# A change to a kernel

A Trainium2 kernel in raw Bass. Each change is traced through the code before it is run; then its result is given, and at the end why.

## The inputs

From the reference program:

~~~python
D_MODEL = 1024
BATCH = 1
SEQ = 512
DEPTH = 1
SB_HEADS = 16
SB_HEAD_DIM = 64
SB_WIDTH = SB_HEADS * SB_HEAD_DIM
RET_HEADS = 4
RET_QK_DIM = 256
RET_V_DIM = 2 * RET_QK_DIM
RET_QK_WIDTH = RET_HEADS * RET_QK_DIM
RET_V_WIDTH = RET_HEADS * RET_V_DIM
N_BRANCH = 2
BLOCK = 128
D_FF = -(-8 * D_MODEL // (3 * 256)) * 256
ROPE_BASE = 10000.0
EPS = 1e-6
N_MOD = 6
IN_SPLITS = (SB_WIDTH, 2 * SB_WIDTH, 3 * SB_WIDTH,
             3 * SB_WIDTH + RET_QK_WIDTH,
             3 * SB_WIDTH + 2 * RET_QK_WIDTH,
             3 * SB_WIDTH + 2 * RET_QK_WIDTH + RET_V_WIDTH,
             3 * SB_WIDTH + 2 * RET_QK_WIDTH + 2 * RET_V_WIDTH)
IN_WIDTH = 3 * SB_WIDTH + 2 * RET_QK_WIDTH + 2 * RET_V_WIDTH + N_BRANCH * D_MODEL
MEM_LEN = 256
MIX_WIDTH = D_MODEL
GDN_HEADS = 4
GDN_HEAD_DIM = 128
GDN_WIDTH = GDN_HEADS * GDN_HEAD_DIM
CFM_WIDTH = MIX_WIDTH - GDN_WIDTH
GDN_SHORT_CONV = 4
CHUNK = 64
CFM_KERNEL = 31
XATTN_HEADS = 4
D_FF_2 = 2816
FFN_CONV = 3
def setup_inputs(seed=0):
    out = dict(first_inputs(seed))
    for name, value in second_inputs(seed + 1).items():
        if name != "x":
            out[name + "_2"] = value
    return out
def setup_inputs(seed=0):
    import zlib
    import numpy as np
    out = dict(_drawn_inputs(seed))
    spreads = {}
    factors = {'g_norm1': 3.233,
     'b_branch': 8.0,
     'g_norm2': 3.221,
     'cfm_ln_b_2': 4.643,
     'ffn_conv_b_2': 3.966,
     'cfm_dw_b_2': 2.728}
    for name, (base, spread) in spreads.items():
        noise = np.random.default_rng([zlib.crc32(name.encode()), seed]).standard_normal(out[name].shape)
        drawn = base * np.exp(spread * noise) if base else spread * noise
        out[name] = jnp.asarray(drawn.astype(out[name].dtype))
    for name, factor in factors.items():
        out[name] = (out[name] * factor).astype(out[name].dtype)
    return out
~~~

## The kernel

This version passes the check below. Parts that the changes do not touch are left out, as marked.

~~~python
from contextlib import ExitStack, contextmanager
import numpy as np
import concourse.bass as bass
from concourse import mybir
F32 = mybir.dt.float32
F32R = mybir.dt.float32r
BF16 = mybir.dt.bfloat16
ALU = mybir.AluOpType
ACT = mybir.ActivationFunctionType
AX = mybir.AxisListType
P = 128
D = 1024
KT = D // P
# ... lines 14 to 25 left out
FT = D_FF // P
N_MOD = 6
NEG = -1e30
MEM = 256
# ... lines 30 to 37 left out
POOL_TAPS = [(n, j) for n in (1, 2, 3) for j in range(CFM_SHARED if n == 3 else 0, CONV_C)]
# ... lines 39 to 45 left out
class At:
    def __init__(self, c, i=None, m=0):
        self.c, self.i, self.m = c, i, m
    def __add__(self, k):
        return At(self.c + k, self.i, self.m)
    def val(self):
        return self.c if self.i is None else self.i * self.m + self.c
    def slot(self, n):
        assert self.m % n == 0
        return self.c % n
    def div(self, n):
        assert self.m % n == 0
        return At(self.c // n, self.i, self.m // n)
class Count:
    def __init__(self, eng, sem):
        self.eng, self.sem, self.at = eng, sem, At(0)
    def own(self, ins):
        ins.then_inc(self.sem, 1)
        self.at = self.at + 1
        self.eng.wait_ge(self.sem, self.at.val())
    def next(self, n=1):
        self.at = self.at + n
        self.eng.wait_ge(self.sem, self.at.val())
    def skip(self, n=1):
        self.at = self.at + n
# ... lines 71 to 73 left out
    with eng.Fori(0, n) as i:
        for (c, per), s in zip(counts, start):
            c.at = At(s, i, per)
        yield i
        for (c, per), s in zip(counts, start):
            assert c.at.c == s + per, (str(c.sem), c.at.c - s, per)
    for (c, per), s in zip(counts, start):
        c.at = At(s + n * per)
PHASES = [
    ("sb_v", 8), ("sb_qk", 24), ("sb_out", 8), ("ret", 64), ("merge", 8), ("out", 8),
    ("ff_in", 44), ("ff_out", 22),
    ("gdn_in", 28), ("mix_out", 8), ("kv", 16), ("xq", 8), ("xo", 8), ("up", 44), ("down", 24),
]
TILES = [
    ("first", 136), ("gdn_in", 25), ("mix_out", 6), ("kv", 8), ("xq", 8), ("x_val", 8), ("xo", 4),
    ("up", 22), ("down", 8),
]
AB, CFM, KVQ, GATE = 0, 1, 9, 21
Q_AT, V_AT = (0, 1, 2, 3, 4, 5, 8, 9), (6, 7, 10, 11, 12, 13, 14, 15)
FAST = 2
DOWN_AT = (("acc", 0), ("acc", 1), ("aux", 3), ("aux", 4), ("aux", 2), ("aux", 0), ("aux", 1), ("aux", 5))
FAST_BANKS = ((3, 1, 4), (0, 2, 5))
LEVELS = 7
HB = P // 2
PACK = GDN_H * HB
COLS = [
    ("c", 8), ("b_ada", 48), ("g_norm1", 8), ("b_branch", 16), ("g_norm2", 8), ("g_final", 8),
    ("norm_g", 48), ("mem_g", 8), ("gdn_conv", 3 * GDN_H * CONV_G), ("cfm_conv", CFM_T * CONV_C), ("cfm_b", CFM_T),
    ("ln_g", CFM_T), ("ln_b", CFM_T), ("gdn_g", 1), ("a_log", 1), ("dt_bias", 1),
    ("ff_conv", 2 * FT * CONV_F), ("ff_conv_b", 2 * FT),
]
def starts(table):
    out, at = {}, 0
    for name, n in table:
        out[name] = at
        at += n
    return out, at
U0, N_UNITS = starts(PHASES)
T0, _ = starts(TILES)
C0, N_COLS = starts(COLS)
# ... lines 114 to 137 left out
def build_program(nc, dram):
    ctx = ExitStack()
    with ctx:
# ... lines 141 to 156 left out
        x_hi = fixed("x_hi", (P, KT, T), F32R)
        x_lo = fixed("x_lo", (P, KT, T), F32R)
        cols = fixed("cols", (P, N_COLS))
        small = fixed("small", (P, N_SMALL))
        mod = fixed("mod", (P, N_MOD * KT))
        gain1 = fixed("gain1", (P, KT))
        gain2 = fixed("gain2", (P, KT))
        c_act = fixed("c_act", (P, KT))
# ... lines 165 to 218 left out
        (hf, t_hi, t_lo, wc_hi0, wc_hi1, wc_lo0, wc_lo1), _ = overlay(
            over, ("hf", (P, FT, T), F32), ("t_hi", (P, 3, KT // 2, T // 2), F32R), ("t_lo", (P, 3, KT // 2, T // 2), F32R),
# ... lines 221 to 223 left out
        xf = hf[:, FT - KT:FT, :]
        h_low = put("h_low", (P, FT, T), F32R, where=over)[0]
        sum4 = spare[:]
        def h_high(k):
            kind, at_ = ((wc_hi0, wc_lo0, wc_hi1, wc_lo1)[k // 3], k % 3) if k < 12 else ((t_hi, t_lo)[(k - 12) // 6], k % 6)
# ... lines 229 to 263 left out
        aux = ctx.enter_context(nc.psum_tensor("aux", [P, 6 * T], F32))
        rs = aux[:, 5 * T:6 * T]
        HALF = [slice(0, T // 2), slice(T // 2, T)]
        half_rs = [rs[:, HALF[0]], aux[:, HALF[1]]]
        second_squares = [aux[:, 4 * T:5 * T][:, HALF[1]], aux[:, HALF[0]], aux[:, 4 * T:5 * T][:, HALF[0]]]
# ... lines 269 to 282 left out
        HALF_K = KT // 2
# ... lines 284 to 286 left out
        early_sum = [aux[:, 3 * T:5 * T].rearrange("p (k n) -> p k n", k=HALF_K),
                     aux[:, T:3 * T].rearrange("p (k n) -> p k n", k=HALF_K)]
# ... lines 289 to 303 left out
        hi_ready, lo_ready, unit_used = sem("hi_ready"), sem("lo_ready"), sem("unit_used")
        acc_free = [sem("acc_free0"), sem("acc_free1")]
        S = {n: sem(n) for n in (
# ... lines 307 to 318 left out
            "sum_made", "pair_made", "sum_hi", "sum_split", "pair_hi", "pair_split",
# ... lines 320 to 343 left out
        def _(sp_):
            def load(u):
# ... lines 346 to 348 left out
                if u.i is None:
                    src = dram["weights"][u.c]
                else:
                    src = dram["weights"][bass.ds(u.val(), 1), :, :].rearrange("a p n -> (a p) n")
                sp_.dma_start(raw[s][:], src).then_inc(raw_loaded[s], 16)
# ... lines 354 to 372 left out
            load(At(5))
            load_ada(5)
            load_ada(6)
            load(At(6))
            load(At(7))
            load_ada(7)
            sp_.dma_start(halves[:], dram["halves"]).then_inc(S["decay_loaded"], 16)
            def load_units(first, end):
                n = (end - first) // 4
                with sp_.Fori(0, n) as i:
                    for j in range(4):
                        load(At(first + j, i, 4))
                for u in range(first + 4 * n, end):
                    load(At(u))
            load_units(U0["sb_qk"], U0["sb_out"] + 4)
            sp_.wait_ge(S["osb_ready"], PAIRS)
            sp_.dma_start(angles[:], dram["tables"][:, 0:2 * T]).then_inc(S["tables_loaded"], 16)
# ... lines 390 to 397 stand in the diff
                    load(At(U0["ret"] + j, i, 16))
                    if j == 3:
                        sp_.wait_ge(S["decay_free"], i + 1)
                        sp_.dma_start(decay[:], dram["tables"][:, bass.ds(i * T + 2 * T, T)]
                                      ).then_inc(S["decay_loaded"], 16)
            rest = U0["ret"] + 64
            ff0 = U0["ff_in"]
            load_units(rest, ff0 + 8)
            for n in range(FT - FAST):
                sp_.wait_ge(S["pair_made"], n + 1)
                load(At(ff0 + 8 + 2 * n))
                load(At(ff0 + 9 + 2 * n))
            load_units(U0["ff_out"] + 4, U0["mix_out"] + 4)
            sp_.wait_ge(S["qk_done"], NB)
            sp_.dma_start(memf[:], dram["mem"]).then_inc(S["input_loaded"], 16)
            load_units(U0["mix_out"] + 4, NU)
            ready = {"resid_ready": 0, "pool_out": 0, "o_ready": NB}
# ... lines 415 to 422 left out
        def _(pool):
            def split_lo(u):
                s = u.slot(RING)
                pool.wait_ge(hi_ready, (u + 1).val())
                nc.gpsimd.tensor_tensor(lo_home(u), raw[s][:], hi_home(u).bitcast(F32),
                                        ALU.subtract).then_inc(lo_ready, 1)
# ... lines 429 to 436 left out
            with loop(pool, (FT - FAST) // 2, [(sums_hi, 2)]) as i:
                for n in range(2):
# ... lines 439 to 442 left out
                    nc.gpsimd.tensor_tensor(wc_lo[n][:, 2 * T:3 * T], sum4, wc_hi[n][:, 2 * T:3 * T].bitcast(F32),
                                            ALU.subtract).then_inc(sums_lo, 1)
# ... lines 445 to 484 left out
        def _(act):
            step = Count(act, S["act_step"])
            own = {n: Count(act, S[n]) for n in S}
            def f(out, in_, func=ACT.Copy, **kw):
                return nc.scalar.activation(out, in_, func, **kw)
            def split_hi(u):
                if u.i is None and u.c >= NU:
                    return
                s = u.slot(RING)
                act.wait_ge(raw_loaded[s], (u.div(RING).val() + 1) * 16)
                if u.i is None and U0["gdn_in"] + 25 <= u.c < U0["gdn_in"] + 28:
                    act.wait_ge(unit_used, (u + (1 - RING)).val())
                    nc.scalar.sem_inc(hi_ready, 1)
                    return
                if u.i is not None or u.c >= RING:
                    act.wait_ge(unit_used, (u + (1 - RING)).val())
                f(hi_home(u), raw[s][:]).then_inc(hi_ready, 1)
            def root(scale):
                own["stat_ready"].next()
                own["root_ready"].own(f(rcol[:, 0:NB], rs[:, 0:NB], ACT.Sqrt, scale=scale, bias=eps[:, 0:1]))
            def roots(sums, scale, dst, done, small=0):
                step.own(f(sums, sums, ACT.Ln, scale=scale, bias=eps[:, small:small + 1]))
                done.own(f(dst, sums, ACT.Exp, scale=-0.5))
            def norm_hi(k):
                own["normed"].next()
                own["norm_hi"].own(f(x_hi[:, k, :], tn[:, k % 2, :], ACT.Identity, bias=mod[:, k:k + 1]))
            def last_square(src, u):
                act.wait_ge(unit_used, u)
                own["last_sq"].own(f(sqt[:], src, ACT.Square))
# ... lines 514 to 527 left out
            step.own(f(c_act[:], cols[:, C0["c"]:C0["c"] + KT], ACT.Silu))
            own["consts_ready"].next(3)
            own["c_ready_act"].own(f(c_pad[:, :, 0], c_act[:]))
# ... lines 531 to 559 left out
            def pair(p):
# ... lines 561 to 565 left out
                def log(h):
                    own["log_ready"].own(f(sp[h][:], sp[h][:], ACT.Ln, bias=1.0))
# ... lines 568 to 573 left out
                def gate(p, u, t):
                    act.wait_ge(unit_used, (u + 1).val())
                    step.own(f(gates[:, p, :], bank(t), ACT.Identity,
                               bias=cols[:, C0["b_branch"] + p:C0["b_branch"] + p + 1]))
# ... lines 578 to 608 left out
            with loop(act, RET_H, [(own["rv_ready"], 4), (own["tile_done"], 8), (own["oraw_ready"], 4),
# ... lines 610 to 638 left out
                own["tile_done"].skip(4)
                for j in range(4):
                    split_hi(u0 + 12 + j + AHEAD)
            for n in range(KT):
# ... lines 643 to 645 left out
                own["gate_ready"].own(f(aux[:, (n % 2) * T:(n % 2 + 1) * T], bank(At(n)), ACT.Sigmoid,
                                        bias=cols[:, C0["b_branch"] + KT + n:C0["b_branch"] + KT + n + 1]))
# ... lines 648 to 659 left out
            def hi_half(k, c):
                own["normed"].next()
                own["norm_hi"].own(f(x_hi[:, k, c], xf[:, k, c], ACT.Identity,
                                     bias=mod[:, 3 * KT + k:3 * KT + k + 1]))
            def square_second(n):
                own["res_ready"].next()
                own["rsq_ready"].own(f(second_squares[n - 4], resid[:, n, HALF[1]], ACT.Square))
            square_half(HALF[0])
# ... lines 668 to 670 left out
            hi_half(0, HALF[0])
            hi_half(1, HALF[0])
            square_second(5)
            split_hi(At(U0["ff_in"] + 1))
            hi_half(2, HALF[0])
            hi_half(3, HALF[0])
            square_second(6)
            hi_half(4, HALF[0])
            hi_half(5, HALF[0])
            split_hi(At(U0["ff_in"] + 2))
            square_half(HALF[1])
            hi_half(6, HALF[0])
            hi_half(7, HALF[0])
            root_half(1)
            for k in range(KT):
                hi_half(k, HALF[1])
            own["tile_done"].skip(4)
            ff0 = U0["ff_in"]
            done = own["tile_done"].at.c
            def split_diff(u):
                own["sum_made"].next()
                split_hi(u)
            def copy_block(u):
                s = u.slot(RING)
                act.wait_ge(raw_loaded[s], (u.div(RING).val() + 1) * 16)
                own["oraw_ready"].own(f(sums12[:, 0:T], raw[s][:, 0:T]))
            def two_sums_hi(n, done_):
                if done_ is not None:
                    act.wait_ge(S["tile_done"], done_.val())
                own["pair_made"].next()
# ... lines 701 to 728 stand in the diff
            split_diff(At(ff0 + 7))
            two_sums_hi(1, None)
            last_sum_hi(1)
            def first_product(n):
                own["tile_done"].next()
                own["tile_done"].skip(3)
                own["oraw_ready"].own(f(tn[:, 0, HALF[0]], fast_banks(n)[0][:, HALF[0]]))
            def fast_gate(n):
                own["logits_ready"].next()
                a = fast_banks(n)[0]
                own["gate_ready"].own(f(a, a, ACT.Silu))
            with loop(act, (FT - FAST) // 2 - 1, [(own["sum_made"], 2), (own["logits_ready"], 2), (own["gate_ready"], 2),
                                                  (own["tile_done"], 8), (own["oraw_ready"], 4), (own["sum_hi"], 2),
                                                  (own["sum_split"], 2), (own["pair_made"], 2), (own["pair_hi"], 2)]) as i:
                for n in range(2):
                    u = At(ff0 + 2 * FAST + 4 + 2 * n, i, 4)
                    first_product(n)
                    own["sum_split"].next()
# ... lines 747 to 751 left out
                    last_sum_hi(n)
            own["tile_f"].skip(FT - FAST - 1)
# ... lines 754 to 774 left out
            own["tile_done"].skip(6)
# ... lines 776 to 793 left out
            taps, made = list(POOL_TAPS), [0]
            def cfm_taps(m):
                for _ in range(min(m, len(taps))):
# ... lines 797 to 800 left out
                    if j == 0:
                        own["tap_ready"].own(f(cfy[:, n, :], x, ACT.Identity, scale=w,
                                               bias=cols[:, C0["cfm_b"] + n:C0["cfm_b"] + n + 1]))
                        continue
                    if product_used(made[0]):
                        act.wait_ge(S["tap_used"], product_used(made[0]))
                    own["tap_ready"].own(f(product(made[0]), x, scale=w))
                    made[0] += 1
# ... lines 809 to 812 left out
            step.own(f(abx[0:GDN_H, :], logits[0:GDN_H, :], ACT.Identity, bias=dt))
            step.own(f(abt[0:GDN_H, :], logits[0:GDN_H, :], ACT.Abs, bias=dt))
            step.own(f(abt[0:GDN_H, :], abt[0:GDN_H, :], ACT.Exp, scale=-1.0))
            own["ab_ready"].own(f(abt[0:GDN_H, :], abt[0:GDN_H, :], ACT.Ln, bias=1.0))
# ... lines 817 to 827 left out
            def decays(c):
                own["gc_masked"].next()
                for h in range(GDN_H):
                    ins = f(dect[:, c, h * P:(h + 1) * P], aux[:, c * T + h * P:c * T + (h + 1) * P], ACT.Exp,
                            bias=ngc[:, c * 4 + h:c * 4 + h + 1])
                    (step if h < 3 else own["dec_ready"]).own(ins)
# ... lines 834 to 875 left out
            assert made[0] <= LATE_TAPS
            cfm_taps(2)
            def take_turned(n):
# ... lines 879 to 883 left out
                for r in QUARTER:
                    ins = f(xt[c].rearrange("p (h n) -> p h n", h=GDN_H)[r, :, r],
                            turned[r, :].rearrange("p (h n) -> p h n", h=GDN_H))
                    (own["x_new"] if r.start else step).own(ins)
# ... lines 888 to 940 left out
            for k in range(CFM_T):
                own["cfn_ready"].next()
                step.own(f(cfy[:, k, :], cfy[:, k, :], ACT.Silu, bias=cols[:, C0["ln_b"] + k:C0["ln_b"] + k + 1]))
# ... lines 944 to 981 left out
            def exps(h):
                own["xmax_ready"].next()
                for t in range(NB):
                    ins = f(px[:, h % 2, t, :], aux[:, (h % 2) * 2 * T + t * MEM:(h % 2) * 2 * T + (t + 1) * MEM], ACT.Exp,
                            scale=XSC, bias=xcols[:, h % 2, 0, t:t + 1], accum_out=xcols[:, h % 2, 1, t:t + 1])
                    (step if t < NB - 1 else own["px_ready"]).own(ins)
# ... lines 988 to 1028 left out
            def first_tap(m, src, n):
# ... lines 1030 to 1032 left out
                own["conv0_ready"].own(f(tn[:, m, :], src, ACT.Identity, scale=w, bias=b))
# ... lines 1034 to 1064 left out
            own["tile_done"].skip(6)
# ... lines 1066 to 1079 left out
        def _(dve):
# ... lines 1081 to 1083 left out
            def col(name, k):
# ... lines 1085 to 1114 left out
            def ada(w, dst, k):
                c = c_act[:, k:k + 1]
# ... lines 1117 to 1125 left out
            def take_rows(k):
                own["ada_rows_done"].next()
                own["ada_used"].at = own["ada_used"].at + 1
                ins = V.tensor_copy(ada_rows[:, k % 2, :], rows_home(k))
                ins.then_inc(S["ada_used"], 2)
                own["ada_used"].next()
            def modulate(k):
# ... lines 1133 to 1136 left out
                step.own(V.tensor_tensor(mod[:, k:k + 1], sums[:, 1:2],
                                         cols[:, C0["b_ada"] + k:C0["b_ada"] + k + 1], ALU.add))
            def low(k):
                own["norm_hi"].next()
                own["x_ready"].own(V.scalar_tensor_tensor(x_lo[:, k, :], tn[:, k % 2, :], mod[:, k:k + 1],
                                                          x_hi[:, k, :].bitcast(F32), ALU.add, ALU.subtract))
# ... lines 1143 to 1154 left out
            def out_lo(t, p):
                own["osb_hi_ready"].next()
                own["osb_ready"].own(V.tensor_tensor(at_tile(osb_lo, p), bank(t), at_tile(osb_hi, p).bitcast(F32),
                                                     ALU.subtract))
                free(t)
            def qk_low(t, hi, lo, scale):
                own["qk_hi_ready"].next()
                own["qk_ready"].own(V.scalar_tensor_tensor(lo[:], bank(t), scale, hi[:].bitcast(F32), ALU.mult, ALU.subtract))
                free(t)
            def pair(p):
# ... lines 1165 to 1173 left out
                def low(h):
                    own["sp_hi_ready"].next()
                    own["sp_split"].own(V.tensor_tensor(sp_lo[h][:], sp[h][:], sp_hi[h][:].bitcast(F32), ALU.subtract))
# ... lines 1177 to 1191 left out
            own["tile_done"].skip(2)
# ... lines 1193 to 1211 left out
            def rotate(u, dst):
# ... lines 1213 to 1219 left out
                step.own(V.tensor_tensor(dst[:, 0, :], dst[:, 0, :], sqt[:], ALU.subtract))
# ... lines 1221 to 1223 left out
            def square(src, first, last):
                end = own["sq_ready"] if last else step
                if first:
                    end.own(V.tensor_tensor(sqacc[:], src, src, ALU.mult))
                else:
                    step.own(V.tensor_tensor(sqt[:], src, src, ALU.mult))
                    end.own(V.tensor_tensor(sqacc[:], sqacc[:], sqt[:], ALU.add))
            dve.wait_ge(S["tables_loaded"], 32)
            own["tile_done"].skip(PAIRS)
            with loop(dve, RET_H, [(own["recip_ready"], 1), (own["rs_ready"], 1), (step, 10 + 3 + 6 + 1 + 1 + 16), (own["qk_rot"], 2), (own["ada_used"], 8), (own["ada1_loaded"], 16 * KT),
# ... lines 1234 to 1244 left out
                for j in range(NB):
                    a, w = TRI_AT[j], TRI_W[j]
                    ins = V.tensor_tensor(rsc[:, a:a + w], aux[:, a:a + w], decay[:, 0:w], ALU.mult)
                    (step if j < NB - 1 else own["rsc_ready"]).own(ins)
                V.sem_inc(S["decay_free"], 1)
                own["decay_free"].skip()
# ... lines 1251 to 1253 left out
                for e in range(RET_VT):
# ... lines 1255 to 1257 left out
                    own["tile_split"].own(V.tensor_tensor(orl[:, e, :], oraw[:, e, :], orh[:, e, :].bitcast(F32),
                                                        ALU.subtract))
# ... lines 1260 to 1262 left out
                step.own(V.tensor_tensor(mod[:, bass.ds(i * KT + 2 * KT, KT)], aux[:, 4 * T:4 * T + KT],
                                         cols[:, bass.ds(i * KT + (C0["b_ada"] + 2 * KT), KT)], ALU.add))
                own["tile_done"].skip(RET_VT)
# ... lines 1266 to 1273 left out
            step.own(V.scalar_tensor_tensor(gain2[:], mod[:, 4 * KT:5 * KT], 1.0,
                                            cols[:, C0["g_norm2"]:C0["g_norm2"] + KT], ALU.add, ALU.mult))
            for n in range(KT):
# ... lines 1277 to 1281 left out
                own["tile_split"].own(V.tensor_tensor(m_lo[:, n, :], m, m_hi[:, n, :].bitcast(F32), ALU.subtract))
            squares = aux[:, 4 * T:5 * T]
            def residual(t, k, gate, last=None):
                r = at_tile(resid, k)
                step.own(V.scalar_tensor_tensor(r, bank(t), mod[:, bass.ds(k + gate * KT, 1)], r, ALU.mult, ALU.add))
# ... lines 1287 to 1293 left out
            def residual_half(n, c):
                r = resid[:, n, c]
                ins = V.scalar_tensor_tensor(r, aux[:, (n - 4) * T:(n - 3) * T][:, c], mod[:, 2 * KT + n:2 * KT + n + 1], r,
                                             ALU.mult, ALU.add)
                if n == KT - 1 or c is HALF[1]:
                    own["res_ready"].own(ins)
                    return
                step.own(ins)
# ... lines 1302 to 1304 left out
            def second(n):
                dve.wait_ge(unit_used, U0["out"] + n + 1)
                residual_half(n, HALF[1])
            def second_square(n):
                own["rsq_ready"].next()
                (own["sq_ready"] if n == KT - 2 else step).own(
                    V.tensor_tensor(sqacc[:, HALF[1]], sqacc[:, HALF[1]], second_squares[n - 4], ALU.add))
            def normed_half(k, h):
                c = HALF[h]
                own["normed"].own(V.scalar_tensor_tensor(xf[:, k, c], resid[:, k, c], gain2[:, k:k + 1], half_rs[h],
                                                         ALU.mult, ALU.mult))
            def low_half(k, c):
                own["norm_hi"].next()
                own["x_ready"].own(V.scalar_tensor_tensor(x_lo[:, k, c], xf[:, k, c], mod[:, 3 * KT + k:3 * KT + k + 1],
                                                          x_hi[:, k, c].bitcast(F32), ALU.add, ALU.subtract))
            for n in range(4, KT):
                own["tile_done"].next()
                residual_half(n, HALF[0])
                V.sem_inc(S["bank_free"], 1)
            own["last_sq"].skip(2)
# ... lines 1325 to 1328 left out
            for h, c in enumerate(HALF):
# ... lines 1330 to 1340 left out
            ff0 = U0["ff_in"]
            shift = [mod[:, 3 * KT + k:3 * KT + k + 1] for k in range(KT)]
            def first_sums(u):
# ... lines 1344 to 1348 left out
                step.own(V.tensor_tensor(s2, s1, a[:, 0:T], ALU.subtract))
            def last_sums(u, again=True):
                a, b = raw[u.slot(RING)], raw[(u + 1).slot(RING)]
                s2 = sums12[:, T:2 * T]
                own["sum_made"].own(V.tensor_tensor(b[:, 0:T], b[:, T:2 * T], s2, ALU.subtract))
                if again:
                    own["pair_split"].next()
                own["pair_made"].own(V.tensor_tensor(sum4, a[:, T:2 * T], s2, ALU.subtract))
            def sum_low(n):
                own["sum_hi"].next()
                own["sum_split"].own(V.tensor_tensor(wc_lo[n][:, 0:2 * T], sums12, wc_hi[n][:, 0:2 * T].bitcast(F32), ALU.subtract))
            def operand_low(out, src, hi, at_):
                dve.wait_ge(S["sum_hi"], at_)
                own["sum_split"].own(V.tensor_tensor(out, src, hi.bitcast(F32), ALU.subtract))
            def hidden(k, src, gate):
                own["gate_ready"].next()
                own["tile_f"].own(V.tensor_tensor(at_tile(hf, k), src, gate, ALU.mult))
            h0, h1 = HALF
# ... lines 1367 to 1396 stand in the diff
            parts = tn[:, 0, :]
            def middle(n, k):
                a, b, c = fast_banks(n)
                own["tile_done"].skip()
                own["tile_done"].next()
                own["oraw_ready"].next()
                own["bank_free"].own(V.tensor_tensor(parts[:, h0], parts[:, h0], c[:, h0], ALU.add))
                step.own(V.tensor_tensor(parts[:, h1], parts[:, h0], c[:, h1], ALU.add))
                own["tile_done"].next()
                own["bank_free"].own(V.tensor_tensor(
                    hf[:, bass.ds(k, 1), :].rearrange("p a (b n) -> p (a b) n", b=2),
                    parts[:, h1].rearrange("p (a n) -> p a n", a=1).broadcast_to([P, 2, T // 2]),
                    b.rearrange("p (a n) -> p a n", a=2), ALU.add))
            def whole(n):
                a, b, c = fast_banks(n)
                own["tile_done"].next()
                own["logits_ready"].own(V.tensor_tensor(a[:, h1], parts[:, h0], b[:, h1], ALU.add))
            with loop(dve, (FT - FAST) // 2 - 1, [(step, 6), (own["oraw_ready"], 4), (own["sum_made"], 2), (own["pair_split"], 2),
                                                  (own["pair_made"], 2), (own["tile_done"], 8), (own["bank_free"], 4),
                                                  (own["logits_ready"], 2), (own["gate_ready"], 2), (own["tile_f"], 2),
                                                  (own["sum_hi"], 2), (own["sum_split"], 2)]) as i:
                for n in range(2):
                    u = At(ff0 + 2 * FAST + 4 + 2 * n, i, 4)
                    middle(n, i * 2 + (FAST + n))
                    first_sums(u)
                    whole(n)
                    last_sums(u)
                    hidden(i * 2 + (FAST + n), at_tile(hf, i * 2 + (FAST + n)), fast_banks(n)[0])
                    sum_low(n)
            def down_low(k):
                own["tile_hi"].next()
                own["tile_split"].own(V.tensor_tensor(h_low[:, k, :], hf[:, k, :], h_high(k).bitcast(F32), ALU.subtract))
# ... lines 1429 to 1439 stand in the diff
            step.own(V.memset(two_sums[:, KT:KT + 1], 1.0))
            step.own(V.tensor_tensor(gain1[:], g_f, cols[:, C0["norm_g"]:C0["norm_g"] + KT], ALU.mult))
            def down_tile(n):
                r, out = resid[:, n, :], ffn_bank(n)
                if n % 4 < 3:
                    own["tile_done"].next()
                else:
                    dve.wait_ge(unit_used, U0["ff_out"] + 11 * (n // 4 + 1))
                own["res_ready"].own(V.scalar_tensor_tensor(r, out, mod[:, 5 * KT + n:5 * KT + n + 1], r, ALU.mult, ALU.add))
            def down_x(n):
                own["norm_hi"].next()
                own["x_ready"].own(V.scalar_tensor_tensor(x_lo[:, n, :], resid[:, n, :], gain1[:, n:n + 1],
                                                          x_hi[:, n, :].bitcast(F32), ALU.mult, ALU.subtract))
            def down_squares(n):
                r, out = resid[:, n, :], ffn_bank(n)
                if n == 0:
                    step.own(V.tensor_tensor(sqacc[:], r, r, ALU.mult))
                    step.own(V.tensor_scalar(spare[:], sqacc[:], two_sums[:, 0:1], None, ALU.mult))
                else:
# ... lines 1459 to 1462 left out
                    else:
                        V.tensor_tensor(sqacc[:], sqacc[:], out, ALU.add).then_inc(S["sq_ready"], 1)
                        own["sq_ready"].skip(2)
                if n < 2:
                    V.sem_inc(acc_free[n], 1)
            for k in range(6, FT):
                down_low(k)
# ... lines 1470 to 1485 left out
            def next_residual(y, gain, x_gain):
                own["rs_ready"].next()
                added = aux[:, 4 * T:5 * T]
                def low(k):
                    own["norm_hi"].next()
                    own["x_ready"].own(V.scalar_tensor_tensor(x_lo[:, k, :], resid[:, k, :], x_gain[:, k:k + 1],
                                                              x_hi[:, k, :].bitcast(F32), ALU.mult, ALU.subtract))
# ... lines 1493 to 1506 left out
                own["sq_ready"].skip()
                invert()
                take_rs()
            def up_residual():
                own["rs_ready"].next()
                added = aux[:, 4 * T:5 * T]
                def low(k):
                    own["norm_hi"].next()
                    own["x_ready"].own(V.scalar_tensor_tensor(x_lo[:, k, :], resid[:, k, :], norm_g[4][:, k:k + 1],
                                                              x_hi[:, k, :].bitcast(F32), ALU.mult, ALU.subtract))
# ... lines 1517 to 1530 left out
                own["sq_ready"].skip()
# ... lines 1532 to 1546 left out
            def cfm_taps(m):
                for _ in range(min(m, len(taps))):
# ... lines 1549 to 1558 left out
                    else:
                        ins = V.scalar_tensor_tensor(y, x, w, y, ALU.mult, ALU.add)
                        (own["cf_dve"] if (n, j) == (3, CFM_SHARED - 1) else step).own(ins)
# ... lines 1562 to 1619 left out
            def conv_tile(k, between=None):
# ... lines 1621 to 1627 left out
                for d in range(1, CONV_G):
                    w = param("gdn_conv", k * CONV_G + CONV_G - 1 - d)
                    ins = V.scalar_tensor_tensor(y[:, d:], bank(t)[:, 0:T - d], w, y[:, d:], ALU.mult, ALU.add)
                    (step if d < CONV_G - 1 else own["conv_ready"]).own(ins)
# ... lines 1632 to 1694 left out
            for n in range(n_solve):
# ... lines 1696 to 1701 left out
                if n < n_solve - NB:
                    own["x_upd"].own(V.tensor_tensor(xm[:, c, :], xm[:, c, :], aux[:, (2 + b) * T:(2 + b) * T + PACK], ALU.subtract))
# ... lines 1704 to 1726 left out
            def output_low(c):
                own["on_hi"].next()
                own["xg_ready"].own(V.tensor_tensor(chunk(x_lo, c), chunk(vf, c), chunk(x_hi, c).bitcast(F32), ALU.subtract))
# ... lines 1730 to 1754 left out
            for k in range(CFM_T):
                own["norm_hi"].next()
                own["xc_ready"].own(V.tensor_tensor(x_lo[:, GDN_H + k, :], cfy[:, k, :], x_hi[:, GDN_H + k, :].bitcast(F32),
                                                    ALU.subtract))
# ... lines 1759 to 1762 left out
            def sublayer_tile(n, src, dst, home, t=None):
                if n == KT - 1:
                    own["last_sq"].next()
                    step.own(V.tensor_copy(dst, src))
                    own["sq_ready"].skip()
                else:
                    step.own(V.tensor_copy(dst, src))
                    step.own(V.tensor_tensor(home, src, dst, ALU.mult))
# ... lines 1771 to 1778 left out
            for n in range(KT):
# ... lines 1780 to 1787 left out
                if n == 0:
                    own["memroot_ready"].next()
                    for k in range(KT):
                        ins = V.scalar_tensor_tensor(memf[:, k, :], memf[:, k, :], param("mem_g", k),
                                                     aux[:, 4 * T:4 * T + MEM], ALU.mult, ALU.mult)
                        (step if k < KT - 1 else own["memn_ready"]).own(ins)
                elif n == 5:
                    own["mem_hi_ready"].next()
                    own["mem_ready"].own(V.tensor_tensor(mem_lo[:], memf[:], mem_hi[:].bitcast(F32), ALU.subtract))
# ... lines 1797 to 1814 left out
            def out_low(h):
                for d in range(2):
                    t, k = At(T0["xq"] + V_AT[2 * h + d]), 2 * h + d
                    own["xo_hi_ready"].next()
                    own["xo_ready"].own(V.tensor_tensor(xo_lo[:, k, :], bank(t), xo_hi[:, k, :].bitcast(F32), ALU.subtract))
                    free(t)
            own["tile_done"].skip(KT)
# ... lines 1822 to 1850 left out
            def up_scaled(n, u):
                dve.wait_ge(unit_used, (u + 1).val())
                src = up_bank(n)
                own["scaled"].own(V.tensor_tensor(src, src, rs_sb, ALU.mult))
            def up_taps(n, c):
                m, src = n % 2, up_bank(n)
                own["conv0_ready"].next()
                for d in range(1, CONV_F):
                    w, y = cols[:, bass.ds(c * CONV_F + (C0["ff_conv"] + CONV_F - 1 - d), 1)], tn[:, m, d:]
                    ins = V.scalar_tensor_tensor(y, src[:, 0:T - d], w, y, ALU.mult, ALU.add)
                    (step if d < CONV_F - 1 else own["conv2_ready"]).own(ins)
# ... lines 1862 to 1874 left out
            def up_low(k):
                own["tile_hi"].next()
                own["tile_split"].own(V.tensor_tensor(at_tile(g_lo, k), ht2[:], at_tile(g_hi, k).bitcast(F32), ALU.subtract))
# ... lines 1878 to 1917 left out
        def _(pe):
# ... lines 1919 to 1959 left out
            def token_tiles(u, banks, hi=x_hi, lo=x_lo, ready=None):
# ... lines 1961 to 1971 left out
            def column_sums(at_, sources, blocks=NB):
                for k, src in enumerate(sources):
                    for b in range(blocks):
                        m = M(aux[:, at_ + b:at_ + b + 1], src[:, b * P:(b + 1) * P], ones[:, 0:1],
                              start=k == 0 and b == 0, stop=k == len(sources) - 1, skip_group_check=True)
                return m
            def spread(at_, col, blocks=NB):
                for b in range(blocks):
                    m = M(aux[:, at_ + b * P:at_ + (b + 1) * P], rcol[:, col + b:col + b + 1].broadcast_to([P, P]), ident,
# ... lines 1981 to 1989 left out
            def two_part_stat(fill=0):
                for k, (src, ready) in enumerate(((sqacc, own["sq_ready"]), (sqt, own["last_sq"]))):
                    ready.next()
                    for b in range(NB):
                        m = M(aux[:, 5 * T + b:5 * T + b + 1], src[:, b * P:(b + 1) * P], ones[:, 0:1],
# ... lines 1995 to 2004 left out
            def modulation(src, m=0):
                for n in range(KT):
                    at_ = (4 - m) * T + n
                    ins = M(aux[:, at_:at_ + 1], src[:, n * P:(n + 1) * P], ones[:, 0:1], start=True, stop=True)
                ins.then_inc(S["ada_ready"], 1)
# ... lines 2010 to 2044 left out
            for k in range(KT):
                own["x_ready"].next()
                cc = slice(k % 2 * T, (k % 2 + 1) * T)
                for n, out in enumerate(v_banks):
# ... lines 2049 to 2051 left out
                    m = three(out, x_hi[:, k, b * P:(b + 1) * P], x_lo[:, k, b * P:(b + 1) * P],
# ... lines 2053 to 2059 left out
            def late_values(b):
                for k in range(KT):
                    cc = slice(k % 2 * T, (k % 2 + 1) * T)
                    m = three(late_bank(b), x_hi[:, k, b * P:(b + 1) * P], x_lo[:, k, b * P:(b + 1) * P],
# ... lines 2064 to 2067 left out
            tile(At(8), At(0), x_hi, x_lo)
            tile(At(9), At(1), x_hi, x_lo)
# ... lines 2070 to 2109 left out
            def gate_part(u, t, first, end):
# ... lines 2111 to 2113 left out
                for k in range(first, end):
                    m = three(bank(t), wt(wh, k), wt(wl, k), x_hi[:, k, :], x_lo[:, k, :], k == 0, k == KT - 1)
                if end == KT:
                    m.then_inc(unit_used, 1)
            def pair(p):
# ... lines 2119 to 2126 left out
                if p < PAIRS - 1:
                    tile(u, t, x_hi, x_lo)
                    tile(u + 1, t + 1, x_hi, x_lo)
# ... lines 2130 to 2164 left out
            with loop(pe, RET_H, [(own["qk_rot"], 2), (own["rv_ready"], 4), (own["rsc_ready"], 1), (own["sq_ready"], 1), (own["recip_ready"], 1),
                                  (own["ada_used"], 8), (own["tile_split"], 4)]) as i:
                u0, t0 = At(U0["ret"], i, 16), At(t_ret, i, 20)
                for n in range(4):
                    tile(u0 + n, t0 + n, x_hi, x_lo)
                token_tiles(u0 + 4, (2, 3, 4, 5))
                tile(u0 + 8, t0 + 4, x_hi, x_lo)
# ... lines 2172 to 2179 left out
                tile(u0 + 9, t0 + 5, x_hi, x_lo)
# ... lines 2181 to 2189 left out
                tile(u0 + 10, t0 + 10, x_hi, x_lo)
                stat()
                tile(u0 + 11, t0 + 11, x_hi, x_lo)
# ... lines 2193 to 2215 left out
            tiles("merge", KT, t_ret + 80, x_hi, x_lo)
# ... lines 2217 to 2223 left out
            def stat_half(h):
                c = HALF[h]
# ... lines 2226 to 2229 left out
            for n in range(4, KT):
                out_half(n, HALF[0]).then_inc(S["tile_done"], 1)
            for n in range(4, KT):
                own["bank_free"].next()
                out_half(n, HALF[1]).then_inc(unit_used, 1)
# ... lines 2235 to 2240 left out
            for h, c in enumerate(HALF):
                for k in range(KT):
                    own["x_ready"].next()
                    for j, (wh, wl) in enumerate(w):
                        m = three(bank(t + j)[:, c], wt(wh, k), wt(wl, k), x_hi[:, k, c], x_lo[:, k, c], k == 0, k == KT - 1)
# ... lines 2246 to 2249 left out
            ff0 = U0["ff_in"]
            for n in (2, 3):
                wh, wl = weights(u + n)
                for k in range(KT):
                    b = (0, 5)[n - 2]
                    m = three(aux[:, b * T:(b + 1) * T], wt(wh, k), wt(wl, k), x_hi[:, k, :], x_lo[:, k, :],
                              k == 0, k == KT - 1)
                m.then_inc(unit_used, 1)
            def operand(n):
                x, y = (x_hi, x_lo), slice(0, HALF_K)
                k, c, t = {"b11": (0, 0, None), "b21": (HALF_K, 0, None), "b22": (HALF_K, 1, None), "t1": (0, 1, None),
                           "t3": (0, 0, 0), "t2": (0, 0, 1), "t4": (0, 0, 2)}[n]
                if t is None:
                    return [z[:, k:k + HALF_K, HALF[c]] for z in x]
                return [z[:, t, :, :] for z in (t_hi, t_lo)]
            def product(out, wh, wl, at_, name, first=False):
                hi, lo = operand(name)
                for k in range(HALF_K):
                    a = slice(at_ * T + k * P, at_ * T + (k + 1) * P)
                    M(out, wh[:, a], hi[:, k, :], start=first and k == 0, stop=False, skip_group_check=True)
                    M(out, wh[:, a], lo[:, k, :], start=False, stop=False, skip_group_check=True)
                    m = M(out, wl[:, a], hi[:, k, :], start=False, stop=k == HALF_K - 1, skip_group_check=True)
                return m
            made = RET_H * RET_VT + KT
            own["sum_split"].next()
            own["sum_split"].skip(3)
            with loop(pe, (FT - FAST) // 2, [(own["pair_split"], 2), (own["sum_split"], 2), (own["bank_free"], 4)]) as i:
                for n in range(2):
                    u, (a, b, c) = At(ff0 + 2 * FAST + 2 * n, i, 4), fast_banks(n)
                    h0, h1 = HALF
                    pe.wait_ge(S["tile_f"], At(made + 1 + n, i, 2).val())
                    wa = weights(u)
                    product(a[:, h0], *wa, 0, "b11", first=True).then_inc(S["tile_done"], 1)
                    wb = weights(u + 1)
                    product(c[:, h1], *wb, 0, "t3", first=True)
                    pe.wait_ge(S["sum_split"], 3)
                    product(b[:, h0], *wb, 1, "t4", first=True)
                    own["sum_split"].next()
                    product(c[:, h0], wc_hi[n], wc_lo[n], 1, "t2").then_inc(S["tile_done"], 1)
                    product(b[:, h1], wc_hi[n], wc_lo[n], 0, "t1").then_inc(S["tile_done"], 1)
                    own["bank_free"].next()
                    product(a[:, h0], *wa, 1, "b21").then_inc(unit_used, 2)
                    own["bank_free"].next()
                    own["pair_split"].next()
                    product(b[:, h1], wc_hi[n], wc_lo[n], 2, "b22").then_inc(S["tile_done"], 1)
            wait_bank(At(t_ret + 94))
            wait_bank(At(t_ret + 95))
            d0 = U0["ff_out"]
            for k in range(FT):
                own["tile_split"].next()
                if k % 2 == 0:
                    wh, wl = weights(At(d0 + k // 2))
                for n in range(4):
# ... lines 2303 to 2327 left out
            def gdn_tile(n, extra=0):
                tile(g0 + n, t0 + n, x_hi, x_lo, extra=extra)
            wait_bank(t0)
            wh, wl = weights(g0)
            for k in range(KT):
# ... lines 2333 to 2335 left out
                m = three(bank(t0), wt(wh, k), wt(wl, k), x_hi[:, k, :], x_lo[:, k, :], k == 0, k == KT - 1)
# ... lines 2337 to 2384 left out
            def to_tokens(src, c, bk):
                for h in range(GDN_H):
                    m = nc.tensor.transpose(aux[:, bk * T + h * P:bk * T + (h + 1) * P], src[:, h, c * P:(c + 1) * P], ident)
# ... lines 2388 to 2442 left out
            for k in range(KT):
                if k == KT - 1:
                    weights(g0 + 27)
                m = three(bank(t0 + 24), wt(wh, k), wt(wl, k), x_hi[:, k, :], x_lo[:, k, :], k == 0, k == KT - 1)
# ... lines 2447 to 2583 left out
            def gated(n, first, end, last):
                out, (wh, wl) = mix_banks[n][:, first:end], mix_w[n]
                for k in range(GDN_H):
                    M(out, wt(wh, k), x_hi[:, k, first:end], start=n != 1 and first == 0 and k == 0, stop=False,
                      skip_group_check=True)
                    M(out, wt(wh, k), x_lo[:, k, first:end], start=False, stop=False, skip_group_check=True)
# ... lines 2590 to 2592 left out
            def channels(n, k):
                out, (wh, wl) = mix_banks[n], mix_w[n]
                M(out, wt(wh, k), x_hi[:, k, :], start=n == 1 and k == GDN_H, stop=False, skip_group_check=True)
                M(out, wt(wh, k), x_lo[:, k, :], start=False, stop=False, skip_group_check=True)
# ... lines 2597 to 2617 left out
            for n in range(4, 8):
                tile(mix_u + n, mix_t + (n - 2), x_hi, x_lo)
# ... lines 2620 to 2630 left out
            def queries(n):
                tile(At(U0["xq"] + n), At(T0["xq"] + Q_AT[n]), x_hi, x_lo)
# ... lines 2633 to 2707 left out
            def up_part(n, first, end):
                wh, wl = weights(At(U0["up"] + n))
                for k in range(first, end):
                    m = three(up_bank(n), wt(wh, k), wt(wl, k), x_hi[:, k, :], x_lo[:, k, :], k == 0, k == KT - 1)
# ... lines 2712 to 2724 left out
            def up_tile(n, u):
                wh, wl = weights(u)
                for k in range(KT):
                    m = three(up_bank(n), wt(wh, k), wt(wl, k), x_hi[:, k, :], x_lo[:, k, :], k == 0, k == KT - 1)
# ... lines 2729 to 2877 left out
def kernel(**inputs):
# ... lines 2879 to 2882 left out
    dram = {n: nc.dram_tensor(f"in_{n}", a.shape, mybir.dt.from_np(a.dtype), kind="ExternalInput").ap()
            for n, a in arrays.items()}
    dram["out"] = nc.dram_tensor("out", (P, KT, T), F32, kind="ExternalOutput").ap()
# ... lines 2886 to 2889 left out
~~~

## The check

Each version is built for the chip and then run in the instruction-level simulator with its race detector on. The run must end, and the outputs must be finite and agree with the reference within bounds. A version can fail by a data race, a semaphore race, a deadlock, NaN or inf, wrong values, a read of memory that it has not written, or a refusal by the build. The simulator fills memory that was never written with NaN and refuses most reads of bytes that still belong to an earlier tile.

## Change 1, to the kernel above

~~~diff
--- before.py
+++ after.py
@@ -390,8 +390,8 @@
             load_units(U0["sb_out"] + 4, U0["ret"])
             with sp_.Fori(0, RET_H) as i:
                 for j in range(16):
-                    if 6 <= j < 14:
-                        n = At(2 * KT + j - 6, i, 8)
+                    if j == 3 or 6 <= j < 13:
+                        n = At(2 * KT + max(j - 5, 0), i, 8)
                         sp_.wait_ge(S["ada_used"], n.val())
                         sp_.dma_start(ada1[:], dram["ada"][bass.ds((n + -2 * KT).val(), 1), :, :]
                                       .rearrange("a p n -> (a p) n")).then_inc(S["ada1_loaded"], 16)
@@ -701,28 +701,33 @@
                 own["sum_hi"].own(f(wc_hi[n][:, 0:2 * T], sums12))
             def last_sum_hi(n):
                 own["pair_hi"].own(f(wc_hi[n][:, 2 * T:3 * T], sum4))
-            def operand_hi(out, src, made=1):
-                own["sum_made"].next(made)
+            def operand_hi(out, src):
                 own["sum_hi"].own(f(out, src))
+            def shifted_hi(t, bias):
+                for k in range(HALF_K):
+                    ins = f(t_hi[:, t, k, :], early_sum[t][:, k, :], ACT.Identity, bias=bias[k])
+                    (step if k < HALF_K - 1 else own["sum_hi"]).own(ins)
             def gate_tile(src):
                 own["gate_ready"].own(f(gate_t[:, 0, :], src, ACT.Silu))
-            split_hi(At(ff0 + 3))
-            operand_hi(t_hi[:, 0, :, :], early_sum[0], 2)
-            operand_hi(t_hi[:, 1, :, :], early_sum[1], 0)
             act.wait_ge(unit_used, ff0 + 1)
             gate_tile(bank(At(0)))
             nc.scalar.sem_inc(acc_free[0], 1)
             copy_block(At(ff0 + 5))
+            own["sum_made"].next()
+            split_hi(At(ff0 + 3))
             split_hi(At(ff0 + 4))
+            own["sum_made"].next()
+            shifted_hi(0, [c_act[:, k:k + 1] for k in range(HALF_K)])
+            own["sum_made"].next()
+            shifted_hi(1, [mod[:, 3 * KT + HALF_K + k:3 * KT + HALF_K + k + 1] for k in range(HALF_K)])
             split_diff(At(ff0 + 5))
             two_sums_hi(0, None)
             operand_hi(t_hi[:, 2, :, :], xf[:, HALF_K:KT, HALF[0]])
-            act.wait_ge(unit_used, ff0 + 3)
+            last_sum_hi(0)
+            act.wait_ge(unit_used, ff0 + 4)
+            operand_hi(x_hi[:, 0:HALF_K, HALF[1]], xf[:, 0:HALF_K, HALF[1]])
             own["tile_f"].next()
             gate_tile(aux[:, 0:T])
-            act.wait_ge(unit_used, ff0 + 4)
-            operand_hi(x_hi[:, 0:HALF_K, HALF[1]], xf[:, 0:HALF_K, HALF[1]])
-            last_sum_hi(0)
             split_hi(At(ff0 + 6))
             own["sum_split"].next(5)
             copy_block(At(ff0 + 7))
@@ -1367,30 +1372,32 @@
             own["bank_free"].skip(4)
             step.own(V.tensor_tensor(c_act[:, 0:HALF_K], mod[:, 3 * KT + HALF_K:4 * KT], mod[:, 3 * KT:3 * KT + HALF_K],
                                      ALU.subtract))
-            def operand_sum(out, src, col, other, op):
-                for k in range(HALF_K):
-                    (step if k < HALF_K - 1 else own["sum_made"]).own(
-                        V.scalar_tensor_tensor(out[:, k, :], src[:, k, :], col[k], other[:, k, :], ALU.add, op))
             x11, x12, x21, x22 = [xf[:, k:k + HALF_K, c] for k in (0, HALF_K) for c in HALF]
             t3, t2 = early_sum
-            operand_sum(t3, x22, [c_act[:, k:k + 1] for k in range(HALF_K)], x12, ALU.subtract)
-            operand_sum(t2, x11, shift[:HALF_K], t3, ALU.add)
+            def shifted_low(t, bias):
+                dve.wait_ge(S["sum_hi"], t + 1)
+                for k in range(HALF_K):
+                    ins = V.scalar_tensor_tensor(t_lo[:, t, k, :], early_sum[t][:, k, :], bias[k],
+                                                 t_hi[:, t, k, :].bitcast(F32), ALU.add, ALU.subtract)
+                    (step if k < HALF_K - 1 else own["sum_split"]).own(ins)
+            own["sum_made"].own(V.tensor_tensor(t3, x22, x12, ALU.subtract))
             dve.wait_ge(unit_used, ff0 + 2)
             hidden(0, bank(At(1)), gate_t[:, 0, :])
             V.sem_inc(acc_free[1], 1)
+            own["sum_made"].own(V.tensor_tensor(t2, x11, t3, ALU.add))
+            step.own(V.tensor_tensor(x21, x21, t2, ALU.subtract))
+            own["sum_made"].own(V.tensor_tensor(x12, x22, t2, ALU.subtract))
             first_sums(At(ff0 + 4))
             last_sums(At(ff0 + 4), again=False)
-            operand_low(t_lo[:, 0, :, :], t3, t_hi[:, 0, :, :], 1)
-            dve.wait_ge(S["sum_hi"], 2)
-            operand_sum(x21, x21, shift[HALF_K:], t2, ALU.subtract)
-            operand_sum(x12, x22, shift[HALF_K:], t2, ALU.subtract)
-            operand_low(t_lo[:, 1, :, :], t2, t_hi[:, 1, :, :], 2)
+            shifted_low(0, [c_act[:, k:k + 1] for k in range(HALF_K)])
+            shifted_low(1, shift[HALF_K:])
             operand_low(t_lo[:, 2, :, :], x21, t_hi[:, 2, :, :], 4)
+            own["sum_hi"].skip(2)
+            sum_low(0)
+            operand_low(x_lo[:, 0:HALF_K, h1], x12, x_hi[:, 0:HALF_K, h1], 5)
+            own["sum_hi"].skip(2)
             dve.wait_ge(unit_used, ff0 + 4)
             hidden(1, aux[:, 5 * T:6 * T], gate_t[:, 0, :])
-            operand_low(x_lo[:, 0:HALF_K, h1], x12, x_hi[:, 0:HALF_K, h1], 5)
-            own["sum_hi"].skip(4)
-            sum_low(0)
             first_sums(At(ff0 + 6))
             last_sums(At(ff0 + 6))
             sum_low(1)
@@ -1429,11 +1436,13 @@
             middle(0, FT - 2)
             whole(0)
             hidden(FT - 2, at_tile(hf, FT - 2), fast_banks(0)[0])
-            for k in range(6):
+            for k in range(2):
                 down_low(k)
             middle(1, FT - 1)
             whole(1)
             hidden(FT - 1, at_tile(hf, FT - 1), fast_banks(1)[0])
+            for k in range(2, 6):
+                down_low(k)
             g_f = cols[:, C0["g_final"]:C0["g_final"] + KT]
             step.own(V.tensor_tensor(two_sums[:, 0:KT], g_f, g_f, ALU.mult))
             step.own(V.tensor_scalar(two_sums[:, 0:KT], two_sums[:, 0:KT], EPS, None, ALU.add))
~~~

### Trace

1. Hunks in order.
- SP `ret` loop: the eight `ada1` loads move from j = 6..13 to j = 3 and 6..12 (`ada_used`, `ada1_loaded`).
- ACT start of `ff_in`: `operand_hi` loses its wait. New `shifted_hi` writes `t_hi[:, 0]` and `t_hi[:, 1]` from `early_sum` with a bias. `gate_tile` and `copy_block(ff0 + 5)` move first, `last_sum_hi(0)` moves up, and the `ff0 + 3` wait goes.
- DVE, same place: sums are taken without shifts, `shifted_low` adds them, and `sum_low(0)` and the `x_lo` write move ahead of `hidden(1)`.
- DVE tail: `down_low(2..5)` moves after `hidden(FT - 1)`.

2. SP indices. `max(j - 5, 0)` gives 0 at j = 3 and 1..7 at j = 6..12, so n = 16 + 8i + 0..7: eight loads, each number once, in order. i = 0 waits for 16..23, i = 1 for 24..31, i = 3 for 40..47. `ada1_loaded` still gains 16 * KT per trip. Each load waits for as many uses as there were loads before it, so the single buffer is not overwritten early.

3. Can the j = 3 wait deadlock? At trip i it needs the eighth use of trip i-1, whose load was issued at j = 12 of that trip. Unit 16i+3 now sits behind it. `slot` asserts `self.m % n == 0`, and `load_units` passes m = 4, so RING divides 4. Unit 16i+3 then reuses a raw slot no older than unit 16i-1. PE first uses it in its own trip i, through `tile(u0 + n, ...)`. ACT's look-ahead, `split_hi(u0 + 12 + j + AHEAD)`, stands at the end of its trip. Should it reach 16i+3, `split_hi` itself waits for `unit_used` of unit 16i-1, after the work feeding DVE's trip. The DVE lines consuming the rows are left out; nothing printed closes a cycle. Whether `ada1` shares bytes with an older tensor is also left out.

4. Algebra, with s1 = `shift[:HALF_K]`, s2 the rest, and `c_act` = s2 - s1. Raw t3 = x22 - x12, and with `c_act` it is the old t3. Raw t2 = x11 + t3; the old value is raw + s1 + s2 - s1 = raw + s2, and both `shifted_hi(1, ...)` and `shifted_low(1, shift[HALF_K:])` use s2. x21 + s2 - (t2 + s2) = x21 - raw t2, and x22 gives the same. All four operands keep their values. `x12` is overwritten only after t3 has read it.

5. `sum_made`. DVE: t3 = 1, t2 = 2, x12 = 3 (x21 is behind `step.own`, waited for first), `last_sums(ff0 + 4)` = 4, `last_sums(ff0 + 6)` = 5. ACT takes 1 before split 3, 2 before `shifted_hi(0)`, 3 before `shifted_hi(1)`, 4 in `split_diff(ff0 + 5)`, 5 in `split_diff(ff0 + 7)`. The total fell from 5 to 4 on both sides. `operand_hi` on x21 and x12 lost its own wait, but comes after 3.

6. `sum_hi`. ACT: shifted 0 = 1, shifted 1 = 2, `two_sums_hi(0)` = 3, t_hi 2 = 4, x_hi = 5, `two_sums_hi(1)` = 6. DVE waits for 1, 2, 4; `skip(2)` then `next` in `sum_low(0)` gives 3; then 5; `skip(2)` and `next` gives 6. Every wait names its producer.

7. `sum_split` is permuted: t_lo 0, 1, 2 are 1, 2, 3, `sum_low(0)` is 4, x_lo is 5, `sum_low(1)` is 6. Does PE read x_lo or `wc_lo` too soon? PE consumes 1 before the loop, `pe.wait_ge(S["sum_split"], 3)` precedes "t4", and after `skip(3)` its next wait is 5, ahead of the first `wc` product and of "t1". Both 4 and 5 are done. At n = 1 it waits for 6. ACT's `next(5)` also covers the read of `sums12` before `copy_block(ff0 + 7)`.

8. PSUM banks. `early_sum[0]` is aux banks 3 and 4, `early_sum[1]` banks 1 and 2. ACT reads 3 and 4 after count 2, when DVE has finished reading t3 for t2; DVE is then at t2 in banks 1 and 2. ACT reads 1 and 2 only after count 3, when DVE has left them. `shifted_low(0)` may overlap `shifted_hi(1)`: 3, 4 against 1, 2. PE's units ff0+2 and ff0+3 use banks 0 and 5. PE enters 3 and 4 after `sum_split` 1, and 1 after 3, when all readers are done. The Trainium skill forbids two engines in one bank and quadrant; none meet here.

9. Legality. The new tensor_tensor sums write 1024 fp32, two banks, in one instruction. The Trainium skill's page "SBUF — State Buffer" measures fp32 VectorE PSUM accesses running into the next bank, and "PSUM — Partial Sum Buffer" limits VectorE to one PSUM tensor input. t3 has none; t2, x21, x12 and `shifted_low` have one. Writes are fp32. Bias columns are [P, 1]; `c_act` is written behind `step.own` before count 1.

10. Lost ordering: `gate_tile` and `copy_block` used to follow two `sum_made` counts. Can they overwrite something live? ACT still waits for `unit_used` ff0+1, and PE takes `x_ready` for every k of both halves before that unit ends, so every `low_half` is done. DVE afterwards touches `c_act`, xf and aux until `hidden(0)`, which waits for the gate. `copy_block` needs unit ff0+5, whose slot comes from ff0+1, already split. The early x21 and x12 writes also find xf unread: every `low_half` followed its `norm_hi`.

11. ACT and DVE cycle? DVE at `hidden(0)` needs `gate_ready`, and ACT issues that before any `sum_made` wait. ACT at count 2 needs t2, after `hidden(0)`. `split_hi(ff0 + 3)` comes later, but PE needs only ff0 and ff0+1 for the `unit_used` count ACT awaits first. ACT's wait for ff0+4 needs units ff0+2 and ff0+3, split by then. DVE's wait for `sum_hi` 5 is served after it, and the second `gate_tile` needs only `hidden(0)`. No ring.

12. x_hi and x_lo half 1 overwrite: ACT writes x_hi after `act.wait_ge(unit_used, ff0 + 4)`. DVE now writes x_lo before its own `unit_used` wait, but after `sum_hi` 5, which follows ACT's wait. PE's reads are ordered through ACT.

13. Earlier `sum_low(0)` and `last_sum_hi(0)` write `wc_lo0` and `wc_hi0` while PE may run unit ff0+3. These are separate members of the overlay, beside hf, and PE then reads x_hi, x_lo and weight homes. `wc_hi[0][:, 0:2T]` was already written without that wait. Bank 0 is read by `gate_tile` after ff0+4, stronger than the old ff0+3.

14. Tail. `down_low` keeps k order, so `tile_hi` and `tile_split` numbers hold. `middle(1)` no longer waits for the `tile_hi` counts of `down_low(2..5)`; it waits for `oraw_ready` and `tile_done`, and PE's last products do not take `tile_split`. ACT's lines there are left out. h_low and hf both start the `over` region, so the subtraction is in place and its delay harms nothing printed.

15. Weighing: no fault is found in printed lines. The riskiest new access is DVE's x_lo write before its own `unit_used` wait, closed by `operand_low(..., 5)` behind ACT's `act.wait_ge(unit_used, ff0 + 4)`. The residue is the unseen home of `ada1` and ACT's tail order. The forecast is that it passes.

Verdict before the run: it passes the check (chance of passing: 83 in 100).

### Result

The version passed the check. It also gave the right result on a Trainium2 chip.

## Why change 1 passed

A near version failed with a data race:

~~~text
PsumBankConflict: PSUM bank conflict (core 0): PE WRITE(aux) and the earlier Activation READ(aux) both use PSUM bank 5, partitions 0-31, and nothing orders them: the earlier instruction is Activation instruction #384 and engine PE is only synchronized with Activation instructions through #382.
Prior Instruction I-2193 : ACT Activation wait:S[act_step]>=45 out=[dt.float32r@t_hi_124_set+256:[[3072, 128], [1, 256]]] in=[dt.float32@aux_set+1792:[[3072, 128], [1, 256]], dt.float32@c_act_69_set+1:[[8, 128], [1, 1]], 1, 0] func=ActivationFunctionType.Identity  update:S[act_step]++1
[cut]
~~~

From that version to this one:

~~~diff
--- before.py
+++ after.py
@@ -92,5 +92,4 @@
 Q_AT, V_AT = (0, 1, 2, 3, 4, 5, 8, 9), (6, 7, 10, 11, 12, 13, 14, 15)
 FAST = 2
-SUMS_EARLY = 4
 DOWN_AT = (("acc", 0), ("acc", 1), ("aux", 3), ("aux", 4), ("aux", 2), ("aux", 0), ("aux", 1), ("aux", 5))
 FAST_BANKS = ((3, 1, 4), (0, 2, 5))
@@ -731,5 +730,5 @@
             gate_tile(aux[:, 0:T])
             split_hi(At(ff0 + 6))
-            own["sum_split"].next(SUMS_EARLY)
+            own["sum_split"].next(5)
             copy_block(At(ff0 + 7))
             split_diff(At(ff0 + 7))
@@ -2282,5 +2281,6 @@
                 return m
             made = RET_H * RET_VT + KT
-            own["sum_split"].skip(4)
+            own["sum_split"].next()
+            own["sum_split"].skip(3)
             with loop(pe, (FT - FAST) // 2, [(own["pair_split"], 2), (own["sum_split"], 2), (own["bank_free"], 4)]) as i:
                 for n in range(2):
@@ -2291,5 +2291,4 @@
                     product(a[:, h0], *wa, 0, "b11", first=True).then_inc(S["tile_done"], 1)
                     wb = weights(u + 1)
-                    pe.wait_ge(S["sum_split"], 1)
                     product(c[:, h1], *wb, 0, "t3", first=True)
                     pe.wait_ge(S["sum_split"], 3)
~~~

The most fragile place is PE's first fast product. `fast_banks(0)` gives a = aux bank 3, the first bank of `early_sum[0]`, which ACT's new `shifted_hi(0, ...)` reads late. The wait for `tile_f` cannot protect it, because `hidden(0)` now runs before those reads.

What protects it is `own["sum_split"].next()` before PE's loop. Count 1 comes from `shifted_low(0)`. That waits for `sum_hi` 1, the end of the four ACT reads, and itself reads the same banks.

The near version had only `skip(4)` there and placed `pe.wait_ge(S["sum_split"], 1)` after "b11". Its message fits exactly. Offset 1792 = 3 * 512 + 256 is `early_sum[0]` at k = 1, with bias `c_act` column 1. The PE instruction is cut; it is likely "b11" into `a[:, h0]`. The message's bank 5 is aux bank 3 if `acc` holds the first two banks.

The change from 4 to 5 in ACT's wait is not in that message. Count 4 is already `sum_low(0)`, the reader of `sums12`.

The rule comes from the message, and the PSUM skill page agrees: two engines in one bank and quadrant need an order. Count 1 also covers "t3" into bank 4, and count 3 covers bank 1 before "t4"; counts 5 and 6 order the operands of the first `wc` products.

The trace in hindsight. The forecast was right. Steps 7 and 8 decided it: PE takes `sum_split` 1 before the loop, and "PE enters 3 and 4 after `sum_split` 1" is the order that the near version lacked for bank 3.

Step 5 is false in "The total fell from 5 to 4 on both sides". The old DVE count is two sums, `last_sums`, x21, x12, `last_sums` = 6, and the new one is 5. ACT goes likewise from 6 to 5. The single waits listed there are right.

Steps 2, 3, 13 and 14 rested partly on left-out lines: the home of `ada1`, its DVE readers, the weight homes and ACT's tail. The passing simulator run and the right result on the chip settle those doubts for this version.

To carry over. When a change delays an engine's reads of a PSUM bank, find the next PE write into that bank and check that PE's wait for the last reader stands before the first such product, not merely before a later one.
